# A change to a kernel

A Trainium2 kernel in raw Bass. Each change is traced through the code before it is run; then its result is given, and at the end why.

## The inputs

From the reference program:

~~~python
D_MODEL = 1024
BATCH = 1
SEQ = 512
DEPTH = 4
N_MIXERS = 4
EPS = 1e-6
CONV_WIDTH = 1024
CONV_K = 3
FOX_HEADS = 8
FOX_HEAD_DIM = 128
FOX_WIDTH = FOX_HEADS * FOX_HEAD_DIM
Q_BLOCK = 128
GDN_HEADS = 8
GDN_HEAD_DIM = 128
GDN_WIDTH = GDN_HEADS * GDN_HEAD_DIM
GDN_CONV_K = 4
GDN_CHUNK = 64
SWA_HEADS = 16
SWA_KV_HEADS = 4
SWA_GROUP = SWA_HEADS // SWA_KV_HEADS
SWA_HEAD_DIM = 64
SWA_WIDTH = SWA_HEADS * SWA_HEAD_DIM
SWA_KV_WIDTH = SWA_KV_HEADS * SWA_HEAD_DIM
WINDOW = 128
ROPE_THETA = 10000.0
N_CONV_LAYERS = (DEPTH + 3) // 4
N_FOX_LAYERS = (DEPTH + 2) // 4
N_GDN_LAYERS = (DEPTH + 1) // 4
N_SWA_LAYERS = DEPTH // 4
DEPTH_2 = 2
N_MIXERS_2 = 2
PLE_DIM = 256
D_FF = 4 * D_MODEL
HG_KDIM = 128
HG_HEADS = D_MODEL // HG_KDIM
HG_VDIM = D_MODEL // HG_HEADS
HG_QK = HG_HEADS * HG_KDIM
HG_V = HG_HEADS * HG_VDIM
HG_CHUNK = 64
N_HGRN = (DEPTH_2 + 1) // 2
MLA_HEADS = 16
MLA_Q_RANK = 384
MLA_KV_RANK = 256
MLA_NOPE = 128
MLA_ROPE = 64
MLA_V = 128
ROPE_BASE = 10000.0
def setup_inputs(seed=0):
    out = dict(first_inputs(seed))
    for name, value in second_inputs(seed + 1).items():
        if name != "x":
            out[name + "_2"] = value
    return out
def setup_inputs(seed=0):
    import zlib
    import numpy as np
    out = dict(_drawn_inputs(seed))
    spreads = {}
    factors = {'swa_sinks': 8.0, 'mla_q_norm_2': 5.824}
    for name, (base, spread) in spreads.items():
        noise = np.random.default_rng([zlib.crc32(name.encode()), seed]).standard_normal(out[name].shape)
        drawn = base * np.exp(spread * noise) if base else spread * noise
        out[name] = __import__('jax').numpy.asarray(drawn.astype(out[name].dtype))
    for name, factor in factors.items():
        out[name] = (out[name] * factor).astype(out[name].dtype)
    return out
~~~

## The kernel

This version passes the check below. Parts that the changes do not touch are left out, as marked.

~~~python
import math
from contextlib import ExitStack
import concourse.bass as bass
import numpy as np
from concourse import mybir
F32 = mybir.dt.float32
F32R = mybir.dt.float32r
I32 = mybir.dt.int32
ALU = mybir.AluOpType
ACT = mybir.ActivationFunctionType
AX = mybir.AxisListType
P = 128
# ... lines 13 to 19 left out
CH = 64
NCH = S // CH
# ... lines 22 to 24 left out
def const_layout():
# ... lines 26 to 30 left out
    c["ident2"] = np.tile(np.eye(CH), (2, 1))
# ... lines 32 to 42 left out
    k = np.arange(CH)
    m = np.zeros((P, CH)); m[:CH] = np.where(k[:, None] <= k[None, :], 1.0, 0.0)
    c["upto"] = m
    m = np.zeros((P, CH)); m[:CH] = np.where(k[:, None] >= k[None, :], 1.0, 0.0)
# ... lines 47 to 52 left out
    c["restart"] = np.tile(np.where(np.arange(S) % CH == 0, 0.0, 1.0), (P, 1))
# ... lines 54 to 63 left out
PARAMS = [("norm_w", 4 * DT), ("final_norm_w", DT), ("conv_w_conv", 3 * DT), ("gdn_w_conv", 4 * 3 * DT),
# ... lines 65 to 74 left out
def param_columns():
    at, cols = 0, {}
    for name, n in PARAMS:
        cols[name] = at
        at += n
    for name in HEAD_COLS:
        cols[name] = at
        at += 1
    return cols, at
JOBS = [("conv", 4 * DT), ("conv_out", DT),
# ... lines 85 to 106 left out
STATS = [("conv", DT, D), ("fox", DT, D), ("gdn", DT, D), ("swa", DT, D), ("final", DT, D),
# ... lines 108 to 117 left out
XSTEPS = ["load", "conv", "fox", "gdn", "swa", "final", "hg", "mlp0", "ple0", "mla", "mlp1", "ple1"]
# ... lines 119 to 128 left out
        self.eng, self.sem, self.base, self.k = eng, sem, 0, 0
    def step(self, ins):
        ins.then_inc(self.sem, 1)
        self.k += 1
    def wait(self):
        self.eng.wait_ge(self.sem, self.base + self.k)
# ... lines 135 to 140 left out
def at(buf, i, n=None):
    return buf[:, bass.ds(i, 1), :].rearrange("p a n -> p (a n)")
def hybrid_stack(nc, weights, x_t, p_t, consts, masks, params, positions, positions_2, sinks, out):
# ... lines 144 to 149 left out
    cols, n_params = param_columns()
    ctx = ExitStack()
    with ctx:
# ... lines 153 to 155 left out
        def sem(name):
            if name not in sems:
                sems[name] = ctx.enter_context(nc.semaphore(name))
            return sems[name]
        K = Names()
        K.nc, K.sem, K.cols, K.out, K.weights, K.x_t, K.p_t = nc, sem, cols, out, weights, x_t, p_t
        K.consts_in, K.params_in, K.positions, K.positions_2, K.sinks_in = consts, params, positions, positions_2, sinks
        K.const = sb("const", [P, n_const])
        K.param = sb("param", [P, n_params])
        K.sinks = sb("sink_rows", [P, 16])
        K.raw = sb("weights_raw", [P, SLOTS, D])
        K.w_hi = sb("weights_high", [P, SLOTS, D], F32R)
        K.w_lo = sb("weights_low", [P, SLOTS, D], F32R)
        K.X = sb("residual", [P, DT, S])
        K.M = sb("mixed", [P, DT, S])
        K.act_hi = sb("activations_high", [P, 2 * DT, S], F32R)
        K.act_lo = sb("activations_low", [P, 2 * DT, S], F32R)
        K.ident_r = sb("ident_r", [P, P], F32R)
        K.mask_r = sb("mask_r", [P, 2 * P], F32R)
        K.sel_r = sb("select_rows", [P, 2, P], F32R)
        K.sq = sb("squares", [P, 2, S])
        K.rstd = sb("rstd", [P, S])
        K.root = sb("root", [P, S])
        K.y = sb("to_split", [P, 2, S])
        K.work = sb("work", [P, WORK])
        K.ps = [ctx.enter_context(nc.psum_tensor(f"bank{k}", [P, S], F32)) for k in range(8)]
        K.job_sems = dict(raw=[sem(f"raw_full{k}") for k in range(SLOTS)], high=sem("weights_high_ready"),
                          low=sem("weights_low_ready"), done=sem("jobs_done"),
                          bank=[sem(f"bank_free{k}") for k in range(SLOTS)])
        def c(name, parts=P):
            a, w = const_cols[name]
            return K.const[0:parts, a:a + w]
        K.c = c
        K.col = lambda name, j: K.param[:, cols[name] + j:cols[name] + j + 1]
# ... lines 190 to 195 left out
        def _(sync):
            sync.dma_start(K.const[:, :], consts).then_inc(sem("constants_in"), 16)
            sync.dma_start(K.param[:, :], params).then_inc(sem("constants_in"), 16)
            sync.dma_start(K.sinks[:, :], sinks[None, :].broadcast_to([P, 16])).then_inc(sem("constants_in"), 16)
            sync.dma_start(K.root[:, 0:2 * P], masks).then_inc(sem("masks_in"), 16)
            def fill(r, j):
                sync.wait_ge(K.job_sems["low"], j + 1)
                sync.dma_start(K.raw[:, r, :], weights[bass.ds(j, 1)].rearrange("a p n -> p (a n)")) \
                    .then_inc(K.job_sems["raw"][r], 16)
            with sync.Fori(0, PADDED_JOBS // SLOTS) as i:
                for r in range(SLOTS):
                    fill(r, i * SLOTS + r)
            for r in range(PADDED_JOBS % SLOTS):
                fill(r, PADDED_JOBS // SLOTS * SLOTS + r)
# ... lines 210 to 243 left out
                dve.sem_inc(K.job_sems["bank"][k], 1)
# ... lines 245 to 254 left out
def weight_high(e, c, i=None):
    js, s, off = e.K.job_sems, c % SLOTS, 0 if i is None else i
# ... lines 257 to 260 left out
def weight_low(e, c, i=None):
    K, s, off = e.K, c % SLOTS, 0 if i is None else i
    e.eng.wait_ge(K.job_sems["high"], off * SLOTS + c + 1)
    K.nc.gpsimd.tensor_tensor(K.w_lo[:, s, :], K.raw[:, s, :], K.w_hi[:, s, :].bitcast(F32),
                              ALU.subtract).then_inc(K.job_sems["low"], 1)
# ... lines 266 to 272 left out
def job_wait(e, c, i=None):
    off = 0 if i is None else i
# ... lines 275 to 278 left out
    e.eng.sem_inc(e.K.job_sems["bank"][c % SLOTS], 1)
def job_start(e, c, i=None):
    off = 0 if i is None else i
# ... lines 282 to 285 left out
    K, s = e.K, c % SLOTS
# ... lines 287 to 304 left out
def split_low(e, stage, k, tile, src):
    e.eng.wait_ge(e.K.sem("split_high_done"), FIRST_SPLIT[stage] + k + 1)
    e.K.nc.vector.tensor_tensor(at(e.K.act_lo, tile), src, at(e.K.act_hi, tile).bitcast(F32),
                                ALU.subtract).then_inc(e.K.sem("split_done"), 1)
STAT_BANK = 7
def stat_scalar(e, stage, source, ready):
    K, (n, feats) = e.K, STAT_SIZE[stage]
    for k in range(0 if stage in SUMMED else n):
# ... lines 313 to 316 left out
        K.nc.scalar.activation(K.sq[:, t % 2, :], source[:, k, :], ACT.Square, scale=feats ** -0.5) \
# ... lines 318 to 320 left out
    K, (n, _) = e.K, STAT_SIZE[stage]
# ... lines 322 to 334 left out
    e.steps.step(e.K.nc.scalar.activation(tmp, src, ACT.Ln, bias=e.K.c("eps")))
    e.steps.wait()
    return e.K.nc.scalar.activation(out, tmp, ACT.Exp, scale=-0.5)
def root_scalar(e, stage):
    K, (n, _) = e.K, STAT_SIZE[stage]
# ... lines 340 to 346 left out
def norm_split_vector(e, stage, split, source, weight, col0, n, tile0=0, free_after=None):
    K = e.K
    if free_after is not None:
# ... lines 350 to 363 left out
def prenorm_pe(e, stage, first_job=None):
    stat_tensor(e, stage)
    if first_job is not None:
# ... lines 367 to 374 left out
    c0 = FIRST_JOB[phase]
# ... lines 376 to 382 left out
    c0 = FIRST_JOB[phase]
# ... lines 384 to 388 left out
def square_tile(e, stage, i, r):
    K, n, first = e.K, i * SLOTS + r, FIRST_SQUARE[stage]
# ... lines 391 to 397 left out
    K.nc.scalar.activation(K.sq[:, (first + r) % 2, :], at(source, n), ACT.Square, scale=D ** -0.5) \
        .then_inc(K.sem("square_ready"), 1)
def add_square(e, stage, i, r):
    K, n, first = e.K, i * SLOTS + r, FIRST_SQUARE[stage]
# ... lines 402 to 406 left out
    K, c0 = e.K, FIRST_JOB[phase]
# ... lines 408 to 420 left out
def conv_pe(e):
    prenorm_pe(e, "conv")
    c0 = FIRST_JOB["conv"]
# ... lines 424 to 428 left out
def conv_buffers(K):
    w = K.work
    b = Names()
    b.c, b.z, b.u, b.t, b.taps = w[:, 0:512], w[:, 512:1024], w[:, 1024:1538], w[:, 1540:2052], w[:, 2052:2055]
    return b
def conv_act(e):
    K, b, c0 = e.K, conv_buffers(e.K), FIRST_JOB["conv"]
    prenorm_act(e, "conv")
    with e.eng.Fori(0, DT) as i:
# ... lines 438 to 446 left out
        K.nc.scalar.activation(b.z, bank_of(e, c0 + 3)[:, :], ACT.Silu).then_inc(K.sem("conv_z"), 1)
# ... lines 448 to 452 left out
def conv_dve(e):
    K, b, c0, v = e.K, conv_buffers(e.K), FIRST_JOB["conv"], e.K.nc.vector
    prenorm_dve(e, "conv", "norm_w", 0)
# ... lines 456 to 458 left out
    with e.eng.Fori(0, DT) as i:
# ... lines 460 to 462 left out
        e.steps.step(v.tensor_copy(b.taps, K.param[:, bass.ds(i * 3 + K.cols["conv_w_conv"], 3)]))
# ... lines 464 to 469 left out
        e.steps.step(v.tensor_scalar(b.t, b.u[:, 0:512], b.taps[:, 0:1], None, ALU.mult))
        e.steps.wait()
        e.steps.step(v.scalar_tensor_tensor(b.t, b.u[:, 1:513], b.taps[:, 1:2], b.t, ALU.mult, ALU.add))
        e.steps.wait()
        e.steps.step(v.scalar_tensor_tensor(b.t, b.u[:, 2:514], b.taps[:, 2:3], b.t, ALU.mult, ALU.add))
# ... lines 475 to 482 left out
        v.tensor_tensor(at(K.act_lo, i + DT), K.y[:, 0, :], at(K.act_hi, i + DT).bitcast(F32),
                        ALU.subtract).then_inc(K.sem("split_done"), 1)
        e.steps.leave(DT)
    out_residual_dve(e, "conv_out")
def evacuated(e, c, i=None):
    off = 0 if i is None else i
    e.eng.wait_ge(e.K.job_sems["bank"][c % SLOTS], off + c // SLOTS + 2)
# ... lines 490 to 501 left out
def y_pair_vector(e, split, i):
    e.eng.wait_ge(e.K.sem("split_high_done"), i + FIRST_SPLIT[split] + 1)
    e.K.nc.vector.tensor_tensor(at(e.K.act_lo, i + DT), e.K.y[:, 0, :], at(e.K.act_hi, i + DT).bitcast(F32),
                                ALU.subtract).then_inc(e.K.sem("split_done"), 1)
# ... lines 506 to 512 left out
def fox_pe(e):
    K, b, nc, c0 = e.K, fox_buffers(e.K), e.K.nc, FIRST_JOB["fox"]
# ... lines 515 to 519 left out
    def head(i, more):
        fill = all_parts(*[job_parts(e, c0 + 3 + r, i) for r in range(4 if more else 1)])
# ... lines 522 to 545 left out
        for step, q, parts in ((scores, 0, 1), (scores, 1, 4), (transposed, 0, 2), (scores, 2, 3), (transposed, 1, 2),
                               (scores, 3, 4), (transposed, 2, 4), (transposed, 3, 2)):
            step(q)
            take(fill, parts)
# ... lines 550 to 556 left out
        take(fill, 10)
# ... lines 558 to 561 left out
def fox_act(e):
    K, b, nc, c0, cf = e.K, fox_buffers(e.K), e.K.nc, FIRST_JOB["fox"], FIRST_JOB["fox_f"]
    prenorm_act(e, "fox")
    weight_high(e, cf + AHEAD)
    st = e.steps
# ... lines 567 to 572 left out
    def head(i, more):
# ... lines 574 to 576 left out
                                 scale=P ** -0.5 if r == 0 else 1.0).then_inc(K.job_sems["bank"][(c0 + r) % SLOTS], 1)
        weight_high(e, c0 + 3 + AHEAD, i)
        for q in range(QT):
# ... lines 580 to 584 left out
            if more and q >= 2:
                weight_high(e, c0 + q + 2 + AHEAD, i)
        job_wait(e, c0 + 3, i)
        nc.scalar.activation(b.z, bank_of(e, c0 + 3)[:, :], ACT.Silu).then_inc(K.job_sems["bank"][(c0 + 3) % SLOTS], 1)
        y_pair_scalar(e, "fox_y", i)
        if more:
# ... lines 591 to 595 left out
def fox_dve(e):
    K, b, nc, c0, cf, st = e.K, fox_buffers(e.K), e.K.nc, FIRST_JOB["fox"], FIRST_JOB["fox_f"], e.steps
# ... lines 598 to 609 left out
    st.step(v.tensor_tensor(x, ee, x, ALU.subtract))
# ... lines 611 to 619 left out
    with e.eng.Fori(0, H8) as i:
        st.enter(i, 8)
        v.tensor_copy(b.sel[0:H8, :], K.const[0:H8, bass.ds(i + a0, 1)].broadcast_to([H8, P])).then_inc(K.sem("fox_sel"), 1)
# ... lines 623 to 640 left out
        for step, q in ((top, 0), (top, 1), (share, 0), (evacuate, 0), (top, 2), (share, 1), (evacuate, 1),
                        (top, 3), (share, 2), (evacuate, 2), (share, 3), (evacuate, 3)):
# ... lines 643 to 651 left out
class Ring:
# ... lines 653 to 661 left out
    def bank(self, use):
        return self.e.K.ps[self.banks[self.find(use)[1]]]
# ... lines 664 to 671 left out
    def wait(self, use, i):
        self.e.eng.wait_ge(self.ready, i * len(self.uses) + self.find(use)[0] + 1)
    def read(self, use, ins):
        ins.then_inc(self.free[self.find(use)[1]], 1)
    def wait_read(self, use, i):
        _, b, k, per = self.find(use)
        self.e.eng.wait_ge(self.free[b], i * per + k + 2)
def job_with_waits(e, c, i, tiles, split, skip=0):
    parts = job_parts(e, c, i, tiles)
    for k in range(len(tiles)):
        split_wait(e, split, k + 1 + skip)
        next(parts)
def job_parts(e, c, i=None, tiles=A_TILES):
    K, s, dst = e.K, c % SLOTS, bank_of(e, c)[:, :]
# ... lines 686 to 693 left out
        yield
def take(parts, n):
    for _ in range(n):
        next(parts, None)
def all_parts(*gens):
    for g in gens:
        yield from g
GC = 128
# ... lines 702 to 708 stand in the diff
    (b.u, b.t, b.x, b.taps, b.bg, b.eg, b.tok, b.f1, b.hb, b.hg, b.hf, b.egl, b.ea, b.umc, b.u0, b.u1, b.s, b.tt, b.w,
     b.sf, b.qkt, b.nwt, b.vn, b.st) = carve(
        K, (3, 516), (3, S), (3, S), (12,), (S,), (S,), (NG, 64), (NG, H8), (NG,), (NG,), (NG,), (NG,),
        (2,), (NG, 64), (NG, 64), (NG, 64), (NG, 64), (NG, 64), (NG, 64), (NG, GC), (NG, GC), (S,), (2, P), (2, P))
    b.um2 = [b.u0, b.u1]
    b.z, b.dt = K.sq[:, 0, :], K.sq[:, 1, :].rearrange("p (a b) -> p a b", a=NG)
    b.um = K.rstd[:, :].rearrange("p (a b) -> p a b", a=NG)
    m = K.M[:, :, :].rearrange("p a b -> p (a b)")
    b.kbe, b.kd, b.vb = (m[:, k * S:(k + 1) * S].rearrange("p (a b) -> p a b", b=P) for k in range(3))
    b.qd, b.o, b.r, b.gates, b.tmp = (m[:, k * S:(k + 1) * S] for k in range(3, 8))
    b.row1, b.row2, b.part = K.act_hi[:, 15, :], K.act_lo[:, 15, :], K.act_hi[:, 14, :]
    b.sel_a, b.sel_b = K.sel_r[:, 0, :], K.sel_r[:, 1, :]
    return b
def by_chunk(a):
    return a.rearrange("p (c j) -> p c j", j=CH)
def chunk(a, c):
    return a[:, c * CH:(c + 1) * CH]
def by_block(a):
    return a.rearrange("p (c j) -> p c j", j=GC)
def block(a, c):
    return a[:, c * GC:(c + 1) * GC]
TOP, BOTTOM = slice(0, CH), slice(CH, GC)
HALVES = (TOP, BOTTOM)
def gdn_pe(e):
    K, b, nc, c0, mm = e.K, gdn_buffers(e.K), e.K.nc, FIRST_JOB["gdn"], e.K.nc.tensor.matmul
    ring = Ring(e, "gdn_aux", (4, 5, 6), GDN_USES)
# ... lines 735 to 738 left out
    for c in range(NG):
        ins = nc.tensor.transpose(K.ps[4][:, c * CH:(c + 1) * CH], block(b.bg, c)[0:CH, :], ident[0:CH, 0:CH])
# ... lines 741 to 744 left out
    def norm_sum(part, j, c):
        e.eng.wait_ge(K.sem("gdn_square"), j * 2 + part + 1)
        mm(bank_of(e, c)[:, :], ones, b.t[:, part, :], start=True, stop=True).then_inc(K.sem("gdn_norm_sum"), 1)
    for part in range(2):
        norm_sum(part, 0, c0 + part)
    job(e, c0 + 3)
    def head(i, more):
        def bank(use):
            return ring.bank(use)
        def halves(use, lhs, rhs, parts=(0, 1)):
            for c in range(NG):
                for n in parts:
# ... lines 757 to 759 left out
        def token_major(use, part):
            ring.claim(use, i)
            settle(e)
            for c in range(NG):
                ins = nc.tensor.transpose(block(bank(use), c), block(b.x[:, part, :], c), ident)
            ring.written(ins)
        fill = all_parts(*[job_parts(e, c0 + 4 + r, i) for r in range(4)]) if more else iter(())
# ... lines 767 to 771 left out
        take(fill, 1)
        e.eng.wait_ge(K.sem("gdn_normed"), i * 2 + 2)
        def products(use, rhs):
            ring.claim(use, i)
            settle(e)
            for c in range(NG):
# ... lines 778 to 780 left out
        take(fill, 6)
        for l in GDN_LEVELS:
# ... lines 783 to 787 left out
            halves(f"w{l}", b.um2[l % 2], b.tt)
            take(fill, 1)
            if l > 1:
                e.eng.wait_ge(K.sem("gdn_s"), i * 4 + l - 1)
            ring.wait_read(f"w{l}", i)
            ring.claim(f"dt{l}", i)
            settle(e)
            halves(f"dt{l}", b.s, b.w)
            if l == 1:
# ... lines 797 to 803 stand in the diff
        ring.wait_read("dt4", i)
        ring.claim("w5", i)
        settle(e)
        halves("w5", b.um2[1], b.tt)
        take(fill, 1)
        e.eng.wait_ge(K.sem("gdn_s"), i * 4 + 4)
        ring.wait_read("w5", i)
        ring.claim("dt5", i)
        settle(e)
# ... lines 813 to 816 left out
        take(fill, 1)
# ... lines 818 to 820 left out
        for c in range(NG):
            ins = mm(chunk(bank("w6")[BOTTOM, :], c), b.um[TOP, c, BOTTOM], b.tt[TOP, c, :], start=True, stop=True)
        ring.written(ins)
        take(fill, 1)
# ... lines 825 to 828 left out
        for c in range(NG):
            ins = mm(chunk(bank("ds6")[TOP, :], c), b.w[BOTTOM, c, :], b.sf[BOTTOM, c, BOTTOM], start=True, stop=True)
        ring.written(ins)
        take(fill, 1)
        ring.wait_read("ds6", i)
        e.eng.wait_ge(K.sem("gdn_tok"), i + 1)
        ring.claim("wt", i)
        settle(e)
        for c in range(NG):
# ... lines 838 to 840 left out
        for c in range(NG):
            ins = mm(block(bank("u"), c), b.sf[:, c, :], b.vb[:, c, :], start=c == 0, stop=False, skip_group_check=True)
        ring.written(ins)
        take(fill, 1)
# ... lines 845 to 848 left out
        for c in range(NG):
            st, vn = b.st[:, c % 2, :], b.vn[:, c % 2, :]
            if c:
                e.eng.wait_ge(K.sem("gdn_state"), i * 3 + c)
                settle(e)
                mm(block(bank("u"), c), block(b.nwt, c), st, start=False, stop=c == NG - 1, skip_group_check=True) \
                    .then_inc(K.sem("gdn_v_ready"), 1)
                mm(block(O, c), st, block(b.qd, c), start=False, stop=False, skip_group_check=True)
                take(fill, 1)
            e.eng.wait_ge(K.sem("gdn_vn"), i * 4 + c + 1)
            settle(e)
            if c < NG - 1:
                ins = mm(block(bank("kst"), c), b.kd[:, c, :], vn, start=True, stop=True)
                if c:
                    ins.then_inc(K.sem("gdn_k_ready"), 1)
                else:
                    ring.written(ins)
# ... lines 866 to 876 stand in the diff
        take(fill, 32)
    head(0, True)
    with e.eng.Fori(0, H8 - 2) as k:
        head(k + 1, True)
    head(H8 - 1, False)
    out_pe(e, "gdn_out", "gdn_y")
def gdn_act(e):
    K, b, nc, c0, st = e.K, gdn_buffers(e.K), e.K.nc, FIRST_JOB["gdn"], e.steps
    act = nc.scalar.activation
    ring = Ring(e, "gdn_aux", (4, 5, 6), GDN_USES)
# ... lines 887 to 901 left out
    act(b.f1, b.tok[:, :, 32:40], ACT.Exp).then_inc(K.sem("gdn_f1_e"), 1)
    def fetch(r, i=None):
        j, c = (0, c0 + r) if i is None else (i + 1, c0 + 4 + r)
        job_wait(e, c, i)
        act(b.u[:, r, 3:515], bank_of(e, c)[:, :], ACT.Copy).then_inc(K.sem("gdn_fetched"), 1)
        if r == 2:
            e.eng.wait_ge(K.sem("gdn_fetched"), j * 3 + 3)
            release(e, c)
    def silu(part, i=None):
# ... lines 911 to 919 stand in the diff
        for part in range(2):
            e.eng.wait_ge(K.sem("gdn_norm_sum"), j * 2 + part + 1)
            act(b.t[:, part, :], bank_of(e, c + part)[:, :], ACT.Ln, bias=K.c("eps")) \
                .then_inc(K.job_sems["bank"][(c + part) % SLOTS], 1)
        for part in range(2):
            evacuated(e, c + part, i)
            act(b.t[:, part, :], b.t[:, part, :], ACT.Exp, scale=-0.5).then_inc(K.sem("gdn_rstd"), 1)
    def y_high(i):
        e.eng.wait_ge(K.sem("y_done"), i + FIRST_SPLIT["gdn_y"] + 1)
        act(at(K.act_hi, i + DT), b.o, ACT.Copy).then_inc(K.sem("split_high_done"), 1)
# ... lines 930 to 936 stand in the diff
        ring.wait_read("gi", i)
        act(b.dt, b.dt, ACT.Exp).then_inc(K.sem("gdn_decay"), 1)
        if not first:
            y_high(i + -1)
        for l in range(1, 6):
            ring.wait(f"w{l}", i)
            ring.read(f"w{l}", act(b.w, by_chunk(ring.bank(f"w{l}")[:, 0:NG * CH]), ACT.Copy))
            if l == 1:
                weight_high(e, c0 + 3 + AHEAD, i)
# ... lines 946 to 954 stand in the diff
                fetch(1, i)
        ring.wait("w6", i)
        ring.read("w6", act(b.w[BOTTOM], by_chunk(ring.bank("w6")[BOTTOM, 0:NG * CH]), ACT.Copy))
        if more:
            weight_high(e, c0 + 6 + AHEAD, i)
        ring.wait("wt", i)
        ring.read("wt", act(b.nwt, ring.bank("wt")[:, :], ACT.Copy, scale=-1.0))
        evacuated(e, c0 + 3, i)
        act(b.z, b.z, ACT.Silu).then_inc(K.sem("gdn_z"), 1)
# ... lines 964 to 972 stand in the diff
        act(b.r, K.ps[7][:, :], ACT.Square, scale=P ** -0.5).then_inc(K.sem("gdn_o_square"), 1)
        act(b.o, K.ps[7][:, :], ACT.Copy, scale=K.col("gdn_norm_w", 0)).then_inc(K.sem("gdn_o_free"), 1)
        if not more:
            nc.scalar.preload_act_table_set("natural_log_exp_and_others")
        ring.wait("o_norm", i)
        ring.read("o_norm", act(b.r, ring.bank("o_norm")[:, :], ACT.Ln, bias=K.c("eps")))
        ring.wait_read("o_norm", i)
        act(b.r, b.r, ACT.Exp, scale=-0.5).then_inc(K.sem("gdn_o_rstd"), 1)
# ... lines 981 to 986 left out
def gdn_pool(e):
    K, b, nc, c0 = e.K, gdn_buffers(e.K), e.K.nc, FIRST_JOB["gdn"]
    tt = nc.gpsimd.tensor_tensor
    def head(i, more):
        for r in range(4 if more else 1):
# ... lines 992 to 994 left out
        tt(b.o, b.o, b.r, ALU.mult).then_inc(K.sem("gdn_scaled"), 1)
        e.eng.wait_ge(K.sem("gdn_z"), i + 1)
        e.eng.wait_ge(K.sem("gdn_scaled"), i + 1)
        tt(b.o, b.o, b.z, ALU.mult).then_inc(K.sem("y_done"), 1)
        e.eng.wait_ge(K.sem("split_high_done"), i + FIRST_SPLIT["gdn_y"] + 1)
        tt(at(K.act_lo, i + DT), b.o, at(K.act_hi, i + DT).bitcast(F32), ALU.subtract).then_inc(K.sem("split_done"), 1)
# ... lines 1001 to 1003 left out
def gdn_dve(e):
    K, b, nc, c0, st, v = e.K, gdn_buffers(e.K), e.K.nc, FIRST_JOB["gdn"], e.steps, e.K.nc.vector
    ring = Ring(e, "gdn_aux", (4, 5, 6), GDN_USES)
    cb = FIRST_JOB["gdn_ba"]
    prenorm_dve(e, "gdn", "norm_w", 2 * DT, cb)
    def step(ins):
        st.step(ins)
        st.wait()
# ... lines 1012 to 1018 left out
    step(v.memset(by_block(tmp)[gated, :, 0:1], 0.0))
    e.eng.wait_ge(K.sem("gdn_beta_e"), 1)
    st.step(v.tensor_scalar(b.bg[0:H8, :], b.bg[0:H8, :], 1.0, None, ALU.add))
    st.step(v.memset(gates[0:CH, :], 0.0))
# ... lines 1023 to 1038 left out
    v.tensor_copy(b.bg[0:CH, :], gates[0:CH, :]).then_inc(K.sem("gdn_gates"), 1)
# ... lines 1040 to 1043 left out
    st.step(v.tensor_tensor(b.row1[32:40, :], gates[0:H8, :], b.row1[0:H8, :].bitcast(F32), ALU.subtract))
    st.step(v.tensor_tensor(b.row1[96:104, :], g, b.part[gated, :].bitcast(F32), ALU.subtract))
    e.eng.wait_ge(K.sem("gdn_gates_t"), 1)
    v.tensor_copy(b.tok, by_chunk(K.ps[4][:, 0:NG * CH])).then_inc(K.sem("gdn_tok_in"), 1)
# ... lines 1048 to 1052 left out
    st.step(v.tensor_tensor(b.row2[32:40, :], eg, b.part[gated, :].bitcast(F32), ALU.subtract))
    e.eng.wait_ge(K.sem("gdn_f1_e"), 1)
    st.step(v.tensor_tensor(b.f1, b.f1, b.tok[:, :, 0:H8], ALU.mult))
    st.wait()
    e.eng.sem_inc(K.sem("gdn_begin"), 1)
    ring.begin()
    e.eng.sem_inc(K.sem("gdn_o_free"), 1)
    n_sel = const_at("gdn_sel")
    def across(a):
# ... lines 1062 to 1071 stand in the diff
            yield
            for n in range(1, 4):
                ins = v.scalar_tensor_tensor(t, u[:, n:n + S], b.taps[:, 4 * part + n:4 * part + n + 1], t,
                                             ALU.mult, ALU.add)
                if n < 3:
                    step(ins)
                else:
                    ins.then_inc(K.sem("gdn_conv"), 1)
                yield
    def normalize(i=None):
        j = 0 if i is None else i + 1
        for part in range(2):
            e.eng.wait_ge(K.sem("gdn_rstd"), j * 2 + part + 1)
            v.scalar_tensor_tensor(b.x[:, part, :], b.x[:, part, :], P ** -0.5 if part == 0 else 1.0, b.t[:, part, :],
                                   ALU.mult, ALU.mult).then_inc(K.sem("gdn_normed"), 1)
    def select(j):
        st.step(v.tensor_copy(b.sel_a, K.const[:, bass.ds(j + n_sel, 1)].broadcast_to([P, P])))
        st.step(v.tensor_copy(b.sel_b, K.const[:, bass.ds(j + n_sel + H8, 1)].broadcast_to([P, P])))
        st.step(v.tensor_copy(b.hb.unsqueeze(2), b.tok[:, :, bass.ds(j, 1)]))
        st.step(v.tensor_copy(b.hg.unsqueeze(2), b.tok[:, :, bass.ds(j + 32, 1)]))
# ... lines 1092 to 1101 stand in the diff
                                         ALU.subtract, ALU.add)
            if c < NG - 1:
                st.step(ins)
        ring.read("gi", ins)
        ring.wait("grow", i)
        st.step(v.tensor_copy(b.egl.unsqueeze(2), by_block(ring.bank("grow")[:, :])[:, :, GC - 1:GC]))
        e.eng.wait_ge(K.sem("gdn_decay"), i + 1)
        ring.wait("beta", i)
        ring.read("beta", v.tensor_tensor(b.um, b.dt, by_block(ring.bank("beta")[:, :]), ALU.mult))
        ring.wait_read("beta", i)
        ring.wait("gram", i)
        ring.read("gram", v.tensor_tensor(b.um, b.um, by_block(ring.bank("gram")[:, :]), ALU.mult))
# ... lines 1114 to 1116 left out
        step(v.tensor_tensor(b.u0, b.umc, each("level0"), ALU.mult))
        step(v.tensor_tensor(b.s, each("ident2"), b.u0, ALU.subtract))
        flat_s, flat_t = (a.rearrange("p a b -> p (a b)") for a in (b.s, b.tt))
        step(v.transpose(flat_t, flat_s))
        v.tensor_tensor(b.u1, b.umc, each("level1"), ALU.mult).then_inc(K.sem("gdn_um"), 1)
        for l in GDN_LEVELS:
            if l >= 2:
                ring.wait(f"w{l - 1}", i)
            v.tensor_tensor(b.um2[(l + 1) % 2], b.umc, each(f"level{l + 1}"), ALU.mult).then_inc(K.sem("gdn_um"), 1)
# ... lines 1126 to 1135 stand in the diff
            if l == 3:
                ring.wait("kt", i)
# ... lines 1138 to 1149 stand in the diff
        e.eng.wait_ge(K.sem("gdn_s"), i * 4 + 4)
        for n, h in enumerate(HALVES):
            ins = v.tensor_tensor(b.sf[h, :, h], b.s[h], by_chunk(ring.bank("ds5")[h, 0:NG * CH]), ALU.subtract)
# ... lines 1153 to 1162 stand in the diff
            else:
                ring.wait("u", i)
            ins = v.tensor_copy(b.vn[:, c % 2, :], block(ring.bank("u"), c))
            ins.then_inc(K.sem("gdn_vn"), 1)
# ... lines 1167 to 1173 stand in the diff
                else:
                    ring.wait("kst", i)
                src, new = block(ring.bank("kst"), c), b.st[:, (c + 1) % 2, :]
                if c == 0:
                    ins = v.tensor_copy(new, src)
                else:
                    e.eng.wait_ge(K.sem("gdn_state"), i * 3 + c)
                    ins = v.scalar_tensor_tensor(new, b.st[:, c % 2, :], b.egl[:, c:c + 1], src, ALU.mult, ALU.add)
                ins.then_inc(K.sem("gdn_state"), 1)
# ... lines 1183 to 1191 stand in the diff
    with e.eng.Fori(0, H8 - 2) as k:
        st.enter(k, GDN_STEPS)
        head(k + 1, True)
        st.leave(H8 - 2)
    head(H8 - 1, False)
    out_residual_dve(e, "gdn_out")
GDN_STEPS = 26
TWO_PI_HI = 6.28125
# ... lines 1200 to 1202 left out
    K, v = e.K, e.K.nc.vector
    e.eng.wait_ge(K.sem("position"), 16 * (n_before + 1))
    ints = K.root[:, :].bitcast(I32)
    def step(ins):
        e.steps.step(ins)
        e.steps.wait()
# ... lines 1209 to 1236 left out
def swa_pe(e):
    K, b, nc, mm = e.K, swa_buffers(e.K), e.K.nc, e.K.nc.tensor.matmul
    ring, kv = Ring(e, "swa_aux", (4, 5, 6, 7), SWA_G), Ring(e, "swa_kv", (4, 5), ["rot", "v"])
    ident = K.c("ident")
    prenorm_pe(e, "swa", FIRST_JOB["swa0"])
    for p in range(2):
        c0 = FIRST_JOB[f"swa{p}"]
# ... lines 1244 to 1259 left out
        with e.eng.Fori(0, 2) as i:
            for s in range(2):
# ... lines 1262 to 1267 left out
                take(z, 4)
# ... lines 1269 to 1283 left out
                take(z, 4)
# ... lines 1285 to 1305 left out
def swa_act(e):
    K, b, act = e.K, swa_buffers(e.K), e.K.nc.scalar.activation
    ring = Ring(e, "swa_aux", (4, 5, 6, 7), SWA_G)
# ... lines 1309 to 1313 left out
        act(dst, bank_of(e, c)[:, :], func, scale=scale).then_inc(K.job_sems["bank"][c % SLOTS], 1)
    for p in range(2):
        c0 = FIRST_JOB[f"swa{p}"]
# ... lines 1317 to 1320 left out
        with e.eng.Fori(0, 2) as i:
            for s in range(2):
# ... lines 1323 to 1335 left out
                evacuate(c + 1, b.z, i, ACT.Silu)
# ... lines 1337 to 1339 left out
def swa_dve(e):
    K, b, nc, st, v = e.K, swa_buffers(e.K), e.K.nc, e.steps, e.K.nc.vector
    ring, kv = Ring(e, "swa_aux", (4, 5, 6, 7), SWA_G), Ring(e, "swa_kv", (4, 5), ["rot", "v"])
# ... lines 1343 to 1348 left out
    def step(ins):
        st.step(ins)
        st.wait()
    for p in range(2):
        c0 = FIRST_JOB[f"swa{p}"]
# ... lines 1354 to 1356 left out
        kv.read("rot", v.tensor_tensor(b.rot, kv.bank("rot")[:, :], b.sin, ALU.mult))
# ... lines 1358 to 1360 left out
        kv.read("v", v.tensor_copy(b.v_tok, kv.bank("v")[:, :].rearrange("p (a d) -> p a d", d=P)))
        with e.eng.Fori(0, 2) as i:
            st.enter(i, 2 * 22)
            for s in range(2):
# ... lines 1365 to 1368 left out
                ring.read(use("rot"), v.tensor_tensor(b.rot, ring.bank(use("rot"))[:, :], b.sin, ALU.mult))
# ... lines 1370 to 1372 left out
                def top(half):
# ... lines 1374 to 1381 left out
                    sink = K.sinks[:, bass.ds(i * 2 + s + 4 * (2 * p + half), 1)].broadcast_to([P, QT])
                    mx, es = b.mx[:, j:j + 4], b.es[:, j:j + 4]
                    step(v.tensor_tensor(mx, mx, sink, ALU.max))
                    step(v.tensor_tensor(es, sink, mx, ALU.subtract))
# ... lines 1386 to 1401 left out
                def moved(half):
                    for n in range(2):
                        u, w = use(f"t{half}{n}"), (4, 3)[n]
                        ring.wait(u, trip)
                        ring.read(u, v.tensor_copy((b.pt0, b.pt1)[half][:, 4 * n:4 * n + w, :],
# ... lines 1407 to 1417 left out
                ring.read(use("o"), v.tensor_tensor(b.rot, ring.bank(use("o"))[:, :], b.z, ALU.mult))
# ... lines 1419 to 1428 left out
    K = e.K
# ... lines 1430 to 1434 left out
def out_m_dve(e, phase, step, add=False, before_end=DT):
    K, c0 = e.K, FIRST_JOB[phase]
# ... lines 1437 to 1454 left out
    K = e.K
    stat_scalar(e, step + "_post", K.M, lambda k: e.eng.wait_ge(K.sem("m_ready"), M_DONE[step] - DT + k + 1))
def post_dve(e, step, weight, col0, split=None):
    K, v = e.K, e.K.nc.vector
# ... lines 1459 to 1480 left out
def hg_pe(e):
    K, b, nc, c0, mm = e.K, hg_buffers(e.K), e.K.nc, FIRST_JOB["hg"], e.K.nc.tensor.matmul
    ring = Ring(e, "hg_aux", (4, 5, 6), HG_USES)
# ... lines 1484 to 1488 left out
    def head(i, more):
        nxt = all_parts(*[job_parts(e, c0 + 4 + r, i) for r in range(4)]) if more else iter(())
        evacuated(e, c0 + 3, i)
        for n in range(2):
            use = f"vt{n}"
            ring.claim(use, i)
            settle(e)
            for c in range(4):
                ins = nc.tensor.transpose(ring.bank(use)[0:CH, c * P:(c + 1) * P], chunk(b.v, 4 * n + c), ident)
            ring.written(ins)
        take(nxt, 14)
        for d in range(2):
# ... lines 1501 to 1504 left out
            for c in range(NCH):
                ins = mm(chunk(ring.bank(use)[0:CH, :], c), chunk(b.ki[:, d, :], c), chunk(b.f[:, d, :], c),
                         start=True, stop=True)
            ring.written(ins)
            take(nxt, 1)
        for d in range(2):
            e.eng.wait_ge(K.sem("hg_k_end"), i * 2 + d + 1)
            for n in range(2):
# ... lines 1513 to 1515 left out
                for c in range(4):
                    ins = nc.tensor.transpose(ring.bank(use)[0:CH, c * P:(c + 1) * P], chunk(b.k[:, d, :], 4 * n + c), ident)
                ring.written(ins)
            take(nxt, 1)
        for d in range(2):
# ... lines 1521 to 1523 left out
            for n in range(2):
# ... lines 1525 to 1527 left out
                for m, c in enumerate(HG_ORDER[d][4 * n:4 * n + 4 - n]):
                    ins = mm(ring.bank(use)[:, m * P:(m + 1) * P], ke[0:CH, c, :], b.v_tok[0:CH, c, :], start=True, stop=True)
                ring.written(ins)
            take(nxt, 3)
# ... lines 1532 to 1534 left out
        for c in range(NCH):
            dst = chunk(O, c)
            mm(dst, b.v_tok[0:CH, c, :], chunk(b.g[0:CH, 0, :], c), start=True, stop=False)
            ins = mm(dst, b.v_tok[0:CH, c, :], chunk(b.g[0:CH, 1, :], c), start=False, stop=False)
# ... lines 1539 to 1544 left out
        take(nxt, 3)
# ... lines 1546 to 1548 left out
        take(nxt, 5)
# ... lines 1550 to 1552 left out
    c0 = FIRST_JOB["hg_gate"]
# ... lines 1554 to 1558 left out
def hg_act(e):
    K, b, nc, c0, act, st = e.K, hg_buffers(e.K), e.K.nc, FIRST_JOB["hg"], e.K.nc.scalar.activation, e.steps
    ring = Ring(e, "hg_aux", (4, 5, 6), HG_USES)
# ... lines 1562 to 1566 left out
    def gates(i=None):
        for d in range(2):
            c = c0 + 1 + d if i is None else c0 + 5 + d
            job_wait(e, c, i)
            act(b.f[:, d, :], bank_of(e, c)[:, :], ACT.Sigmoid).then_inc(K.job_sems["bank"][c % SLOTS], 1)
    def head(i, more):
        for r, dst, func, scale in ((0, b.q, ACT.Copy, P ** -0.5), (3, b.v, ACT.Copy, 1.0)):
            job_wait(e, c0 + r, i)
            act(dst, bank_of(e, c0 + r)[:, :], func, scale=scale).then_inc(K.job_sems["bank"][(c0 + r) % SLOTS], 1)
        if more:
# ... lines 1577 to 1587 left out
        if more:
            weight_high(e, c0 + 5 + AHEAD, i)
        for d in range(2):
            for n in range(2):
                use = f"ke{d}{'ab'[n]}"
                ring.wait(use, i)
                ring.read(use, act((b.ke0, b.ke1)[d][0:CH, 4 * n:4 * n + 4, :],
                                   ring.bank(use)[0:CH, :].rearrange("p (c d) -> p c d", d=P), ACT.Copy))
        if more:
# ... lines 1597 to 1599 left out
        act(b.g[:, 0, :], K.ps[7][:, :], ACT.Square, scale=P ** -0.5).then_inc(K.sem("hg_o_square"), 1)
        if more:
            gates(i)
        ring.wait("o_norm", i)
        ring.read("o_norm", act(b.g[:, 0, :], ring.bank("o_norm")[:, :], ACT.Ln, bias=K.c("eps")))
# ... lines 1605 to 1610 left out
    c0 = FIRST_JOB["hg_gate"]
    split = FIRST_SPLIT["hg_y"]
    with e.eng.Fori(0, DT // SLOTS) as i:
        for r in range(SLOTS):
# ... lines 1615 to 1617 left out
            act(b.q, bank_of(e, c0 + r)[:, :], ACT.Silu).then_inc(K.job_sems["bank"][(c0 + r) % SLOTS], 1)
# ... lines 1619 to 1621 left out
def hg_dve(e):
    K, b, nc, c0, st, v = e.K, hg_buffers(e.K), e.K.nc, FIRST_JOB["hg"], e.steps, e.K.nc.vector
    ring = Ring(e, "hg_aux", (4, 5, 6), HG_USES)
    def step(ins):
        st.step(ins)
        st.wait()
    rows = K.param[:, K.cols["hg_lb_logits_2"]:K.cols["hg_lb_logits_2"] + 3 * DT].rearrange("p (a t) -> p a t", a=3)
    step(v.tensor_tensor(b.mx, rows[:, 0, :], rows[:, 1, :], ALU.max))
    step(v.tensor_tensor(b.mx, b.mx, rows[:, 2, :], ALU.max))
    v.tensor_tensor(b.e3, rows, b.mx.unsqueeze(1).broadcast_to([P, 3, DT]), ALU.subtract).then_inc(K.sem("hg_lb_in"), 1)
# ... lines 1632 to 1640 left out
    def head(i, more):
        step(v.tensor_copy(b.hp[:, 0:1], b.lb[:, bass.ds(i, 1)]))
        step(v.tensor_copy(b.hp[:, 1:2], b.one_lb[:, bass.ds(i, 1)]))
        step(v.tensor_copy(b.hp[:, 2:3], K.param[:, bass.ds(i + K.cols["hg_o_norm_2"], 1)]))
# ... lines 1645 to 1652 left out
        for n in range(2):
            use = f"vt{n}"
            ring.wait(use, i)
            ring.read(use, v.tensor_copy(b.v_tok[0:CH, 4 * n:4 * n + 4, :],
                                         ring.bank(use)[0:CH, :].rearrange("p (c d) -> p c d", d=P)))
# ... lines 1658 to 1664 left out
        for d in range(2):
            end = CH - 1 if d == 0 else 0
            g = b.g[:, d, :]
            step(v.tensor_copy(b.gl[:, d, :].unsqueeze(2), by_chunk(g)[:, :, end:end + 1]))
# ... lines 1669 to 1671 left out
            step(v.tensor_tensor(by_chunk(g), b.gl[:, d, :].unsqueeze(2).broadcast_to([P, NCH, CH]), by_chunk(g), ALU.subtract))
# ... lines 1673 to 1678 left out
        for d in range(2):
            use = f"at{d}"
            ring.wait(use, i)
            mask = K.c("upto" if d == 0 else "from")[0:CH, 0:CH].unsqueeze(1).broadcast_to([CH, NCH, CH])
            ring.read(use, v.tensor_tensor(by_chunk(b.g[0:CH, d, :]), by_chunk(ring.bank(use)[0:CH, :]), mask, ALU.mult))
        for d in range(2):
            order, S_ = HG_ORDER[d], (b.st0, b.st1)[d]
            end = CH - 1 if d == 0 else 0
            for n in range(7):
# ... lines 1688 to 1694 left out
                else:
                    ins = v.scalar_tensor_tensor(S_[:, nxt, :], S_[:, c, :], b.eg[:, d, c * CH + end:c * CH + end + 1], src,
# ... lines 1697 to 1708 left out
    c0 = FIRST_JOB["hg_gate"]
# ... lines 1710 to 1722 left out
    c0 = FIRST_JOB[name]
# ... lines 1724 to 1740 left out
    K, relu, c0 = e.K, mlp_buffers(e.K), FIRST_JOB[name]
# ... lines 1742 to 1756 left out
def mlp_dve(e, name, layer):
    K, relu, c0, v = e.K, mlp_buffers(e.K), FIRST_JOB[name], e.K.nc.vector
# ... lines 1759 to 1763 left out
    with e.eng.Fori(0, 4) as q:
        with e.eng.Fori(0, TRIP) as i:
            for r in range(SLOTS):
# ... lines 1767 to 1775 left out
                v.tensor_tensor(at(K.act_lo, n + DT), K.y[:, 0, :], at(K.act_hi, n + DT).bitcast(F32),
                                ALU.subtract).then_inc(K.sem("split_done"), 1)
# ... lines 1778 to 1793 left out
    ring = Ring(e, "ple_aux", (4, 5, 6, 7), PLE_USES)
    c0 = FIRST_JOB[name + "_gate"]
# ... lines 1796 to 1801 left out
    c0 = FIRST_JOB[name + "_proj"]
# ... lines 1803 to 1813 left out
    K, act, emb = e.K, e.K.nc.scalar.activation, ple_embedding(e.K)
# ... lines 1815 to 1822 left out
    c0 = FIRST_JOB[name + "_gate"]
# ... lines 1824 to 1964 left out
def mla_act(e):
# ... lines 1966 to 1982 left out
    for k in range(4):
# ... lines 1984 to 1987 left out
        turn.read("second", act(mla_turned(b, 2 * k + 1), turn.bank("second")[:, :], ACT.Copy, scale=scale))
    for part, out in ((0, "mla_outa"), (1, "mla_outb")):
        c0 = FIRST_JOB[("mla_a", "mla_b")[part]]
        with e.eng.Fori(0, 2) as i:
            for s in range(2):
# ... lines 1993 to 1997 left out
                ring.read(f"n1_{s}", act(b.qn[:, 1, :], ring.bank(f"n1_{s}")[:, :], ACT.Copy, scale=scale))
# ... lines 1999 to 2001 left out
                ring.read(use, act(b.v[:, 1, :], ring.bank(use)[:, :], ACT.Copy))
                job_wait(e, c + 1, i)
                act(b.v[:, 0, :], bank_of(e, c + 1)[:, :], ACT.Copy).then_inc(K.job_sems["bank"][(c + 1) % SLOTS], 1)
                for what in MLA_ORDER[4:]:
# ... lines 2006 to 2008 left out
                    if what[0] == "s":
# ... lines 2010 to 2012 left out
                        ring.read(use, act(b.p[h][q % 2], ring.bank(use)[:, :], ACT.Exp, bias=b.stat(b.mx, h, q),
                                           accum_out=b.stat(b.sum, h, q)))
                    elif what[0] == "t":
                        ring.wait(use, trip)
                        ring.read(use, act(b.pt[h][:, :, q * P:(q + 1) * P],
# ... lines 2018 to 2024 left out
def mla_dve(e):
# ... lines 2026 to 2028 left out
    def step(ins):
        st.step(ins)
        st.wait()
# ... lines 2032 to 2044 left out
    key.read("rot", v.tensor_tensor(b.rot, key.bank("rot")[:, :], b.sin, ALU.mult))
    key.wait_read("rot", 0)
    step(v.tensor_tensor(b.kr, b.kr, b.rot, ALU.add))
    for k in range(4):
        for s in range(2):
# ... lines 2050 to 2052 left out
            turn.read(use, v.tensor_tensor(b.rot, turn.bank(use)[:, :], b.sin, ALU.mult))
# ... lines 2054 to 2058 left out
    for part, out in ((0, "mla_outa"), (1, "mla_outb")):
        c0 = FIRST_JOB[("mla_a", "mla_b")[part]]
        with e.eng.Fori(0, 2) as i:
            st.enter(i, 2 * MLA_STEPS)
            for s in range(2):
# ... lines 2064 to 2066 left out
                for what in MLA_VECTOR_ORDER:
                    use, h, q = f"{what}_{s}", int(what.strip("stovk")[0]), int(what[-1])
                    if what[0] == "k":
                        ring.wait(use, trip)
                        ring.read(use, v.tensor_copy(b.kn[:, h, :], ring.bank(use)[:, :]))
                    elif what[0] == "v":
                        ring.wait(use, trip)
                        ring.read(use, v.tensor_copy(b.v_tok[h], ring.bank(use)[:, :].rearrange("p (a d) -> p a d", d=P)))
# ... lines 2075 to 2084 left out
                    else:
# ... lines 2086 to 2088 left out
                        v.tensor_tensor(at(K.act_lo, t), ring.bank(use)[:, :], at(K.act_hi, t).bitcast(F32),
                                        ALU.subtract).then_inc(K.sem("split_done"), 1)
# ... lines 2091 to 2097 left out
PROGRAM = {
    "conv": (conv_pe, conv_act, conv_dve),
# ... lines 2100 to 2118 left out
def wide(parts):
    a = np.zeros((parts[0][1].shape[0], P), parts[0][1].dtype)
    for place, w in parts:
        a[:, place:place + w.shape[1]] = w
    return a
def weight_jobs(w):
    jobs = []
    def per_head(m, parts, n=H8):
        return [chunked(m[:, q * D + h * P:q * D + (h + 1) * P]) for h in range(n) for q in parts]
# ... lines 2128 to 2171 left out
def parameter_block(w):
    parts = []
    for name, n in PARAMS:
# ... lines 2175 to 2177 left out
        if name == "gdn_w_conv":
# ... lines 2179 to 2181 left out
        parts.append(a)
    for name in HEAD_COLS:
# ... lines 2184 to 2186 left out
        parts.append(a)
    return np.concatenate(parts, 1)
# ... lines 2189 to 2207 left out
~~~

## The check

Each version is built for the chip and then run in the instruction-level simulator with its race detector on. The run must end, and the outputs must be finite and agree with the reference within bounds. A version can fail by a data race, a semaphore race, a deadlock, NaN or inf, wrong values, a read of memory that it has not written, or a refusal by the build. The simulator fills memory that was never written with NaN and refuses most reads of bytes that still belong to an earlier tile.

## Change 1, to the kernel above

~~~diff
--- before.py
+++ after.py
@@ -702,7 +702,7 @@
 NG = S // GC
 GDN_LEVELS = range(1, 5)
 GDN_USES = (["gi", "beta", "grow", "gram"]
-            + ["w1", "dt1", "qk", "w2", "dt2", "kt", "w3", "dt3", "vt", "w4", "dt4"]
+            + ["w1", "dt1", "qk", "w2", "dt2", "kt", "w3", "dt3", "w4", "dt4", "vt"]
             + ["w5", "dt5", "ds5", "w6", "ds6", "wt", "u", "kst", "o_norm"])
 def gdn_buffers(K):
     b = Names()
@@ -797,7 +797,8 @@
                 products("qk", 0)
             if l == 2:
                 token_major("kt", 1)
-            if l == 3:
+            if l == 4:
+                e.eng.wait_ge(K.sem("gdn_silu"), i * 3 + 3)
                 token_major("vt", 2)
             take(fill, 1)
         e.eng.wait_ge(K.sem("gdn_um"), i * 5 + 5)
@@ -866,11 +867,11 @@
             ins = mm(block(O, c), vn, b.qkt[:, c, :], start=c == 0, stop=c == NG - 1, skip_group_check=True)
             if c < NG - 1:
                 take(fill, 1)
+            if more and c == NG - 2:
+                for part in range(2):
+                    norm_sum(part, i + 1, c0 + 4 + part)
         ins.then_inc(K.sem("gdn_o"), 1)
-        take(fill, 2)
-        if more:
-            for part in range(2):
-                norm_sum(part, i + 1, c0 + 4 + part)
+        take(fill, 3)
         e.eng.wait_ge(K.sem("gdn_o_square"), i + 1)
         ring.claim("o_norm", i)
         ring.written(mm(bank("o_norm")[:, :], ones, b.r, start=True, stop=True))
@@ -911,9 +912,8 @@
         j = 0 if i is None else i + 1
         e.eng.wait_ge(K.sem("gdn_conv"), j * 3 + part + 1)
         act(b.x[:, part, :], b.t[:, part, :], ACT.Silu).then_inc(K.sem("gdn_silu"), 1)
-        if part < 2:
-            e.eng.wait_ge(K.sem("gdn_silu"), j * 3 + part + 1)
-            act(b.t[:, part, :], b.x[:, part, :], ACT.Square).then_inc(K.sem("gdn_square"), 1)
+        e.eng.wait_ge(K.sem("gdn_silu"), j * 3 + part + 1)
+        act(b.t[:, part, :], b.x[:, part, :], ACT.Square).then_inc(K.sem("gdn_square"), 1)
     def roots(i=None):
         j, c = (0, c0) if i is None else (i + 1, c0 + 4)
         nc.scalar.preload_act_table_set("natural_log_exp_and_others")
@@ -930,7 +930,7 @@
     for r in range(3):
         weight_high(e, c0 + r + AHEAD)
         fetch(r)
-    for part in range(3):
+    for part in range(2):
         silu(part)
     roots()
     def head(i, first, more):
@@ -946,9 +946,11 @@
                 job_wait(e, c0 + 3, i)
                 act(b.z, bank_of(e, c0 + 3)[:, :], ACT.Copy).then_inc(K.job_sems["bank"][(c0 + 3) % SLOTS], 1)
             if more and l == 2:
+                fetch(0, i)
                 weight_high(e, c0 + 4 + AHEAD, i)
-            if more and l == 3:
-                fetch(0, i)
+            if l == 3:
+                e.eng.wait_ge(K.sem("gdn_conv"), i * 3 + 3)
+                act(b.x[:, 2, :], b.t[:, 2, :], ACT.Silu).then_inc(K.sem("gdn_silu"), 1)
             if more and l == 4:
                 weight_high(e, c0 + 5 + AHEAD, i)
             if more and l == 5:
@@ -964,9 +966,8 @@
         if more:
             silu(0, i)
             silu(1, i)
+            roots(i)
             fetch(2, i)
-            silu(2, i)
-            roots(i)
         e.eng.wait_ge(K.sem("gdn_o"), i + 1)
         if not first:
             e.eng.wait_ge(K.sem("split_done"), i + FIRST_SPLIT["gdn_y"])
@@ -1062,10 +1063,10 @@
         return a.unsqueeze(2).broadcast_to([P, NG, P])
     def each(name, parts=slice(0, P)):
         return K.c(name)[parts, 0:CH].unsqueeze(1).broadcast_to([parts.stop - parts.start, NG, CH])
-    def convolutions(i=None):
-        j = 0 if i is None else i + 1
-        step(v.tensor_copy(b.taps, K.param[:, bass.ds(j * 12 + K.cols["gdn_w_conv"], 12)]))
-        for part in range(3):
+    def convolutions(j, parts):
+        if 0 in parts:
+            step(v.tensor_copy(b.taps, K.param[:, bass.ds(j * 12 + K.cols["gdn_w_conv"], 12)]))
+        for part in parts:
             e.eng.wait_ge(K.sem("gdn_fetched"), j * 3 + part + 1)
             u, t = b.u[:, part, :], b.t[:, part, :]
             step(v.tensor_scalar(t, u[:, 0:S], b.taps[:, 4 * part:4 * part + 1], None, ALU.mult))
@@ -1092,10 +1093,10 @@
         step(v.tensor_copy(b.hf.unsqueeze(2), b.f1[:, :, bass.ds(j, 1)]))
         e.eng.sem_inc(K.sem("gdn_head"), 1)
     select(0)
-    take(convolutions(), 12)
+    take(convolutions(0, (0, 1)), 8)
     normalize()
     def head(i, more):
-        conv = convolutions(i) if more else iter(())
+        conv_v, conv = convolutions(i, (2,)), convolutions(i + 1, (0, 1)) if more else iter(())
         ring.wait("gi", i)
         for c in range(NG):
             ins = v.scalar_tensor_tensor(b.dt[:, c, :], block(ring.bank("gi"), c), b.hg[:, c:c + 1], K.c("upto_neg"),
@@ -1126,10 +1127,6 @@
             if l == 1:
                 e.eng.wait_ge(K.sem("gdn_normed"), i * 2 + 2)
                 ring.read("grow", v.tensor_tensor(b.qd, b.x[:, 0, :], ring.bank("grow")[:, :], ALU.mult))
-            ring.wait(f"dt{l}", i)
-            ring.read(f"dt{l}", v.tensor_tensor(b.tt, b.tt, by_chunk(ring.bank(f"dt{l}")[:, 0:NG * CH]), ALU.subtract))
-            ring.wait_read(f"dt{l}", i)
-            v.transpose(flat_s, flat_t).then_inc(K.sem("gdn_s"), 1)
             if l == 2:
                 ring.wait("qk", i)
                 ring.read("qk", v.tensor_tensor(b.qkt, by_block(ring.bank("qk")[:, :]), b.dt, ALU.mult))
@@ -1138,12 +1135,14 @@
                 src = by_block(ring.bank("kt")[:, :])
                 st.step(v.tensor_tensor(b.kbe, src, across(b.hf), ALU.mult))
                 ring.read("kt", v.tensor_tensor(b.kd, src, b.dt[:, :, GC - 1:GC].broadcast_to([P, NG, P]), ALU.mult))
+            ring.wait(f"dt{l}", i)
+            ring.read(f"dt{l}", v.tensor_tensor(b.tt, b.tt, by_chunk(ring.bank(f"dt{l}")[:, 0:NG * CH]), ALU.subtract))
+            ring.wait_read(f"dt{l}", i)
+            v.transpose(flat_s, flat_t).then_inc(K.sem("gdn_s"), 1)
+            if l < 3:
+                take(conv_v, 2)
             if l == 4:
-                ring.wait("vt", i)
-                ring.read("vt", v.tensor_tensor(b.vb, by_block(ring.bank("vt")[:, :]), across(b.hb), ALU.mult))
-                st.wait()
-                ring.wait_read("vt", i)
-                e.eng.sem_inc(K.sem("gdn_tok"), 1)
+                take(conv, 2)
         ring.wait("dt5", i)
         ring.read("dt5", v.tensor_tensor(b.tt[TOP], b.tt[TOP], by_chunk(ring.bank("dt5")[TOP, 0:NG * CH]), ALU.subtract))
         ring.wait("ds5", i)
@@ -1153,10 +1152,14 @@
             if n == 0:
                 st.step(ins)
         ring.read("ds5", ins)
+        ring.wait("vt", i)
+        ring.read("vt", v.tensor_tensor(b.vb, by_block(ring.bank("vt")[:, :]), across(b.hb), ALU.mult))
+        ring.wait_read("vt", i)
+        e.eng.sem_inc(K.sem("gdn_tok"), 1)
         take(conv, 2)
         ring.wait("ds6", i)
         ring.read("ds6", v.tensor_scalar(b.sf[TOP, :, BOTTOM], by_chunk(ring.bank("ds6")[TOP, 0:NG * CH]), -1.0, None, ALU.mult))
-        take(conv, 2)
+        take(conv, 3)
         for c in range(NG):
             if c:
                 e.eng.wait_ge(K.sem("gdn_v_ready"), i * 3 + c)
@@ -1167,7 +1170,8 @@
             if c == NG - 1:
                 e.eng.wait_ge(K.sem("gdn_vn"), i * 4 + NG)
                 e.eng.sem_inc(ring.free[ring.find("u")[1]], 1)
-            take(conv, 1)
+            if c == 0:
+                take(conv, 1)
             if c < NG - 1:
                 if c:
                     e.eng.wait_ge(K.sem("gdn_k_ready"), i * 2 + c)
@@ -1183,9 +1187,7 @@
                 if c == NG - 2:
                     e.eng.wait_ge(K.sem("gdn_state"), i * 3 + NG - 1)
                     e.eng.sem_inc(ring.free[ring.find("kst")[1]], 1)
-                take(conv, 1)
         if more:
-            take(conv, 12)
             select(i + 1)
             normalize(i)
     head(0, True)
~~~

### Trace

1. The diff, hunk by hunk.
- `GDN_USES`: `vt` moves from between `dt3` and `w4` to after `dt4`. The ring is `gdn_aux` on PSUM banks 4, 5, 6.
- `gdn_pe` levels: `token_major("vt", 2)` moves from l = 3 to l = 4, behind a wait on `gdn_silu` for `i * 3 + 3`.
- `gdn_pe` state loop: `norm_sum` moves to c = NG - 2; `take(fill, 2)` becomes 3.
- `silu`: now only parts 0 and 1; the first call loop is `range(2)`.
- `gdn_act` levels: `fetch(0, i)` moves to l = 2; the Silu of `b.x[:, 2, :]` is at l = 3 behind `gdn_conv`.
- `gdn_act` tail: `roots(i)` comes before `fetch(2, i)`.
- `convolutions(j, parts)`: split into `conv_v` (part 2, this head) and `conv` (parts 0 and 1, next head).
- `gdn_dve` levels: the `dt{l}` read and transpose move below the `qk`/`kt` reads, with new takes; the `vt` read leaves l = 4.
- `gdn_dve` after `ds5`: the `vt` read and the `gdn_tok` increment land here; the remaining takes of `conv` are rearranged.

2. Semaphore counts for silu and conv.
ACT increments `gdn_silu` to 1, 2 in the prologue, 3 at l = 3 of head 0, then 4, 5 from `silu(0, 0)`, `silu(1, 0)`, and 6 at l = 3 of head 1. The waits `j * 3 + part + 1` ask for 4 and 5 with j = 1, and PE asks for `i * 3 + 3` = 3. DVE increments `gdn_conv` to 1, 2 in the prologue, 3 from `conv_v` in head 0, 4 and 5 from `conv`. ACT's l = 3 wait asks for 3. `gdn_square` gets two per head, as `j * 2 + part + 1` expects. These agree in head 0, a middle head and the last.

3. Are the generators emptied, and do the steps still total 26?
One part yields 4 times. `conv_v` is taken 2 + 2 at l = 1, 2, so its fourth yield is reached and its `gdn_conv` increment is emitted. `conv` is taken 2 + 2 + 3 + 1 = 8 of 8. Steps by the old form are 1 + 3 * 3 = 10; by the new form 3 + (1 + 6) = 10. Only `st.wait()` left the `vt` read, not a step, so `GDN_STEPS` is undisturbed.

4. Can `b.taps` be overwritten for head i + 1 while part 2 of head i still reads it?
The copy is issued by `take(conv, 2)` at l = 4, after DVE has waited for `dt4`. `dt4` follows `ring.wait_read("w4", i)` on PE, the `w4` read follows ACT's `gdn_conv` wait for `i * 3 + 3` at l = 3, and that increment is attached to the last part-2 instruction. The chain orders the two. `fetch(2, i)` writing `b.u[:, 2, ...]` stands behind the same ACT wait.

5. Does the earlier `fetch(0, i)` starve anything?
It needs job c0 + 4. PE's printed takes before w2 are 1, 6, 1 and 1, nine in all, against the eight tiles that `range(len(tiles))` suggests per job. The weights issued after the fetch, `c0 + 4 + AHEAD`, belong to a later job. Its body is partly left out, but no cycle shows there.

6. `norm_sum` at c = 2.
PE waits for `gdn_square`, which needs `silu(0, i)` and `silu(1, i)`, which need both parts of `conv`. The last take is at c = 0 on DVE, before DVE needs anything from PE's c = 2. The destination banks are job banks already fetched, and the open accumulation in O is in bank 7. `fetch(2, i)` now follows `roots(i)` and needs job c0 + 6 before `gdn_o_square`; PE has taken one part more than before by that wait. No cycle here.

7. The ring, with its new order.
Indices are now: gi 0, beta 1, grow 2, gram 3, w1 4, dt1 5, qk 6, w2 7, dt2 8, kt 9, w3 10, dt3 11, w4 12, dt4 13, vt 14, w5 15, dt5 16, ds5 17, w6 18, ds6 19, wt 20, u 21, kst 22, o_norm 23. `Ring.find` is left out; the constructor receives only three banks and the list, and 24 uses give 8 per bank, so rotation (index mod 3) is the reading the interface supports. The old order fits it: qk, kt, vt all fell on bank 4. Under it, `vt` is 14 mod 3 = 2, bank 6; `w5` is bank 4; `dt5` is bank 5; `ds5` is 17 mod 3 = 2, bank 6. PE writes w4, dt4, vt, w5, dt5, ds5, which matches the ready counts in `ring.wait`.

8. Who frees bank 6 between `vt` and `ds5`?
The only reader of `vt` is DVE: `ring.read("vt", v.tensor_tensor(b.vb, ...))`. It now stands after `ring.read("ds5", ins)`, and DVE reaches it only past `ring.wait("ds5", i)`. PE cannot write `ds5` into bank 6 until the `vt` reader has incremented `free` for that bank. So DVE waits for `ds5` ready (count `i * 24 + 18`), PE waits for `vt` free, and that increment lies behind DVE's wait in the same stream. Could another engine supply the increment? ACT reads only w, gi, wt and o_norm; manual `sem_inc` calls exist for `u` and `kst`, which are banks 4 and 5. None helps.

9. How did the old order avoid this?
`vt` had index 12, bank 4, and its next user was `w5`. DVE read `vt` at l = 4 straight after the `dt4` transpose, before waiting on `dt5`. The new order moves the read past the next use of its bank.

10. Is the claim on `ds5` certain?
Lines 813 to 816, where `ds5` is written, are left out. Every printed ring write is preceded by `ring.claim(use, i)`, including `dt5` directly above. Without a claim PE would overwrite `vt` unread, a different failure but still not a pass.

11. The remaining places.
The `qk` and `kt` reads moved ahead of `dt{l}`; PE writes `qk` after `dt1` and `kt` after `dt2`, and DVE handles `qk` at l = 2 and `kt` at l = 3, each already written without needing the later dt read. `gdn_tok` is awaited by PE only before `wt`, after `ds6`.

12. Weighing.
Steps 2 to 6 close. Step 8 is a cycle met in head 0 on every schedule: PE held at the claim of `ds5` by the unread `vt`, DVE held at `ring.wait("ds5", i)` ahead of the `vt` read, ACT then held at `w6`. The forecast is a deadlock, with the unseen `Ring.find` and lines 813 to 816 as the only doubt.

Verdict before the run: it deadlocks (chance of passing: 5 in 100).

### Result

The version deadlocked.

~~~text
DeadlockException: Deadlock detected!
simulate(): machine quiescent with 7 timeline(s) still parked — deadlock:
  Core 0: ACT waits for PE, PE waits for ACT.
  The program has branches, so an instruction said to be still to come may never run.
  Core 0: ACT is stuck at I-748 (Activation, kernel.py:959): gdn_aux_ready (Sem141) is 17 and must be >= 19. PE I-4467 (Matmult, kernel.py:758) would add 1, but comes 8 instructions after I-4459, where PE is stuck; 54 more instructions would add to it.
  Core 0: PE is stuck at I-4459 (EventSemaphore, just before kernel.py:758): gdn_aux_free6 (Sem144) is 5 and must be >= 6. ACT I-753 (Activation, kernel.py:963) would add 1, but comes 3 instructions after I-748, where ACT is stuck; 19 more instructions would add to it.
  Core 0: DVE is stuck at I-10228 (EventSemaphore, just before kernel.py:1151): gdn_aux_ready (Sem141) is 17 and must be >= 18. PE I-4467 (Matmult, kernel.py:758) would add 1, but comes 8 instructions after I-4459, where PE is stuck; 54 more instructions would add to it.
  Core 0: SP is stuck at I-14172 (FusedRegOps, just before kernel.py:203): weights_low_ready (Sem105) is 95 and must be >= 96. PL I-145 (TensorTensor, kernel.py:264) adds 1 on each pass of its loop, and PL is stuck in that loop at I-157; 10 more instructions would add to it.
  Core 0: PL is stuck at I-157 (TensorTensor, kernel.py:264): weights_high_ready (Sem104) is 91 and must be >= 92. ACT I-751 (Activation, kernel.py:260) would add 1, but comes 2 instructions after I-748, where ACT is stuck; 95 more instructions would add to it.
~~~

## Trying a fix

Step 8 found this cycle. `gdn_aux_ready` 17 means `dt5` was written; DVE needs 18 for `ds5`. PE needs `gdn_aux_free6` at 6, the missing `vt` read; ACT's 19 is `w6`. That read must precede DVE's `ds5` wait and may still follow the `dt5` read.

~~~diff
--- before.py
+++ after.py
@@ -1146,4 +1146,8 @@
         ring.wait("dt5", i)
         ring.read("dt5", v.tensor_tensor(b.tt[TOP], b.tt[TOP], by_chunk(ring.bank("dt5")[TOP, 0:NG * CH]), ALU.subtract))
+        ring.wait("vt", i)
+        ring.read("vt", v.tensor_tensor(b.vb, by_block(ring.bank("vt")[:, :]), across(b.hb), ALU.mult))
+        ring.wait_read("vt", i)
+        e.eng.sem_inc(K.sem("gdn_tok"), 1)
         ring.wait("ds5", i)
         e.eng.wait_ge(K.sem("gdn_s"), i * 4 + 4)
@@ -1153,8 +1157,4 @@
                 st.step(ins)
         ring.read("ds5", ins)
-        ring.wait("vt", i)
-        ring.read("vt", v.tensor_tensor(b.vb, by_block(ring.bank("vt")[:, :]), across(b.hb), ALU.mult))
-        ring.wait_read("vt", i)
-        e.eng.sem_inc(K.sem("gdn_tok"), 1)
         take(conv, 2)
         ring.wait("ds6", i)
~~~

PE writes `vt` and `dt5` without needing the `vt` read, so DVE reaches it, raises bank 6's free count to 6 and lets PE claim `ds5`. Ring totals and `GDN_STEPS` stay the same. The risk is what the deadlock hid: the removed `st.wait()` before `gdn_tok` leaves `kbe` covered by DVE's completion order, as the `gi` loop already relies on, and the moved `norm_sum` and fetches run for the first time. The traced counts close, so passing is likely. Chance of passing: 81 in 100.

The patched version passed the check.

The run confirms that the moved block ends the deadlock and that the removed `st.wait()` does no harm in the simulator; the patched version was not run on a chip. It is a cure. It gives up reading `vt` after `ds5` but keeps the read after `dt5`; before `ring.wait("dt5", i)` would also serve. In the forecast, "fetches run for the first time" is false of `fetch(0, i)` and `fetch(1, i)`: ACT stood past both.

## Why change 1 failed

The code decides: a use must be read before its reader waits for the next use of the same bank. Before the change, `vt` was read at l = 4, ahead of the next wait on its bank. The headline pairs ACT with PE because ACT's `wt` read would also raise that semaphore; the missing increment is DVE's. A chip would hang too, since its engines synchronise only through semaphores, as the Trainium skill's architecture page states.

The trace in hindsight. The trace's forecast was right, by the right cause; steps 7 and 8 decided it.

Step 8 is false in "ACT reads only w, gi, wt and o_norm". DVE reads `gi`, by `ring.read("gi", ins)`; ACT only calls `ring.wait_read("gi", i)`. The cycle is unaffected. Step 10 says too much in "Every printed ring write is preceded by `ring.claim(use, i)`": no claim is printed for `w6`, `ds6`, `u` or `kst`, because lines before those writes are left out.

Step 7's index mod 3 rested on the left-out `Ring.find`, and step 10's claim on left-out lines. The first run bears out both: PE stands at a wait on bank 6 with `dt5` written and `ds5` not. Steps 2 to 6 and 11 found no further fault, which fits the patched version, where those edits stay and only the `vt` block is moved.

To carry over. When a use is moved in a ring of shared banks, recompute the bank of every use whose place in the order changed and which later use falls on it. Then check that no release of a use stands behind a wait for the next use of its bank, or for anything else that the writer does only after claiming that next use.
